# Depthwise convolution of the conformer block: tap work for the last two channel blocks moved from the vector engine to the tensor engine

A Trainium2 kernel in raw Bass, reviewed for correctness before it was run.

## The reference

~~~python
import math
import jax
import jax.numpy as jnp
from jax import lax
import numpy as np
D_MODEL = 1024
BATCH = 1
SEQ = 1024
DEPTH = 2
GRID_W = 64
CTX_LEN = 256
N_MIXERS = 2
MIXER_MLA = 0
MIXER_CONV = 1
N_A = (DEPTH + 1) // 2
N_B = DEPTH // 2
MLA_HEADS = 8
Q_LORA = 384
KV_LORA = 128
NOPE_DIM = 128
ROPE_DIM = 64
V_DIM = 128
QK_DIM = NOPE_DIM + ROPE_DIM
ROPE_THETA = 10000.0
Q_BLOCK = 128
CONV_WIDTH = 31
FFN_DIM = 2816
FFN_CONV_WIDTH = 3
EPS = 1e-6
kernel_name = "hybrid_mla_conformer_dit_block"
def rmsnorm(x, g):
    xf = x.astype(jnp.float32)
    y = xf * lax.rsqrt(jnp.mean(xf * xf, axis=-1, keepdims=True) + EPS)
    return y.astype(x.dtype) * g
def layernorm(x, g, b):
    xf = x.astype(jnp.float32)
    mu = jnp.mean(xf, axis=-1, keepdims=True)
    var = jnp.mean(jnp.square(xf - mu), axis=-1, keepdims=True)
    y = (xf - mu) * lax.rsqrt(var + EPS)
    return y.astype(x.dtype) * g + b
def modulate(h, shift, scale):
    return h * (1 + scale) + shift
def depthwise_conv(x, w):
    k, ch = w.shape
    pad = (k - 1) // 2
    return lax.conv_general_dilated(
        x, w[:, None, :].astype(x.dtype), window_strides=(1,), padding=[(pad, pad)],
        dimension_numbers=("NWC", "WIO", "NWC"), feature_group_count=ch)
def rope_tables(seq_len):
    rows = seq_len // GRID_W
    row = jnp.repeat(jnp.arange(rows, dtype=jnp.float32), GRID_W)
    col = jnp.tile(jnp.arange(GRID_W, dtype=jnp.float32), rows)
    n = ROPE_DIM // 4
    inv = ROPE_THETA ** (-jnp.arange(n, dtype=jnp.float32) / n)
    ang_r = row[:, None] * inv
    ang_c = col[:, None] * inv
    ang = jnp.concatenate([ang_r, ang_r, ang_c, ang_c], axis=-1)
    return jnp.cos(ang), jnp.sin(ang)
def apply_rope_2d(x, cos, sin):
    xf = x.astype(jnp.float32)
    xs = xf.reshape(xf.shape[:-1] + (2, 2, ROPE_DIM // 4))
    rot = jnp.stack([-xs[..., 1, :], xs[..., 0, :]], axis=-2).reshape(xf.shape)
    out = xf * cos[None, :, None, :] + rot * sin[None, :, None, :]
    return out.astype(x.dtype)
def mla_project(h, w_dqkv, g_q, w_uq, g_kv, w_ukv, cos, sin, with_q):
    b, l, _ = h.shape
    if with_q:
        d = h @ w_dqkv
        cq, dkv = d[..., :Q_LORA], d[..., Q_LORA:]
    else:
        dkv = h @ w_dqkv[:, Q_LORA:]
    ckv, kr = dkv[..., :KV_LORA], dkv[..., KV_LORA:]
    kv = (rmsnorm(ckv, g_kv) @ w_ukv).reshape(b, l, MLA_HEADS, NOPE_DIM + V_DIM)
    k_nope, v = kv[..., :NOPE_DIM], kv[..., NOPE_DIM:]
    kr = kr[:, :, None, :]
    if cos is not None:
        kr = apply_rope_2d(kr, cos, sin)
    k = jnp.concatenate([k_nope, jnp.broadcast_to(kr, (b, l, MLA_HEADS, ROPE_DIM))], axis=-1)
    q = None
    if with_q:
        q = (rmsnorm(cq, g_q) @ w_uq).reshape(b, l, MLA_HEADS, QK_DIM)
        q_nope, q_rope = q[..., :NOPE_DIM], q[..., NOPE_DIM:]
        if cos is not None:
            q_rope = apply_rope_2d(q_rope, cos, sin)
        q = jnp.concatenate([q_nope, q_rope], axis=-1)
    return q, k, v
def mla_mixer(h_lat, h_ctx, w_dqkv, g_q, w_uq, g_kv, w_ukv, w_o, cos, sin, ctx_out):
    b, s, _ = h_lat.shape
    scale = 1.0 / math.sqrt(QK_DIM)
    q_lat, k_lat, v_lat = mla_project(h_lat, w_dqkv, g_q, w_uq, g_kv, w_ukv, cos, sin, True)
    q_ctx, k_ctx, v_ctx = mla_project(h_ctx, w_dqkv, g_q, w_uq, g_kv, w_ukv, None, None, ctx_out)
    k_all = jnp.concatenate([k_ctx, k_lat], axis=1).astype(jnp.float32)
    v_all = jnp.concatenate([v_ctx, v_lat], axis=1).astype(jnp.float32)
    n_blk = s // Q_BLOCK
    qb = q_lat.reshape(b, n_blk, Q_BLOCK, MLA_HEADS, QK_DIM).transpose(1, 0, 2, 3, 4)
    def attend_block(q_blk):
        sc = jnp.einsum("bqhd,bkhd->bhqk", q_blk.astype(jnp.float32), k_all) * scale
        p = jax.nn.softmax(sc, axis=-1)
        return jnp.einsum("bhqk,bkhd->bqhd", p, v_all).astype(q_blk.dtype)
    o = lax.map(attend_block, qb)
    o = o.transpose(1, 0, 2, 3, 4).reshape(b, s, MLA_HEADS * V_DIM)
    y_lat = o @ w_o
    y_ctx = None
    if ctx_out:
        sc = jnp.einsum("bqhd,bkhd->bhqk", q_ctx.astype(jnp.float32),
                        k_ctx.astype(jnp.float32)) * scale
        p = jax.nn.softmax(sc, axis=-1)
        oc = jnp.einsum("bhqk,bkhd->bqhd", p, v_ctx.astype(jnp.float32)).astype(h_ctx.dtype)
        y_ctx = oc.reshape(oc.shape[0], oc.shape[1], MLA_HEADS * V_DIM) @ w_o
    return y_lat, y_ctx
def conformer_conv(h, w_pw1, b_pw1, w_dw, b_dw, g_ln, b_ln, w_pw2, b_pw2):
    u = h @ w_pw1 + b_pw1
    a, g = jnp.split(u, 2, axis=-1)
    u = a * jax.nn.sigmoid(g)
    u = depthwise_conv(u, w_dw) + b_dw
    u = jax.nn.silu(layernorm(u, g_ln, b_ln))
    return u @ w_pw2 + b_pw2
def conv_ffn(h, w_up, w_dw, b_dw, w_down):
    u = depthwise_conv(h @ w_up, w_dw) + b_dw
    gate, val = jnp.split(u, 2, axis=-1)
    return (jax.nn.silu(gate) * val) @ w_down
def setup_inputs(seed: int = 0) -> dict:
    key = jax.random.key(seed)
    ks = iter(jax.random.split(key, 40))
    f32 = jnp.float32
    D = D_MODEL
    def nrm(shape, scale):
        return jax.random.normal(next(ks), shape, f32) * scale
    def gain(shape):
        return 1.0 + nrm(shape, 0.05)
    return {
        "x": nrm((BATCH, SEQ, D), 1.0),
        "c": nrm((BATCH, D), 1.0),
        "ctx": nrm((BATCH, CTX_LEN, D), 1.0),
        "c_ctx": nrm((D,), 1.0),
        "w_mod": nrm((DEPTH, D, 6 * D), 0.5 * D ** -0.5),
        "b_mod": nrm((DEPTH, 6 * D), 0.01),
        "g_pre_mix": gain((DEPTH, D)),
        "g_post_mix": gain((DEPTH, D)),
        "g_pre_ffn": gain((DEPTH, D)),
        "g_post_ffn": gain((DEPTH, D)),
        "mla_w_dqkv": nrm((N_A, D, Q_LORA + KV_LORA + ROPE_DIM), D ** -0.5),
        "mla_g_q": gain((N_A, Q_LORA)),
        "mla_w_uq": nrm((N_A, Q_LORA, MLA_HEADS * QK_DIM), Q_LORA ** -0.5),
        "mla_g_kv": gain((N_A, KV_LORA)),
        "mla_w_ukv": nrm((N_A, KV_LORA, MLA_HEADS * (NOPE_DIM + V_DIM)), KV_LORA ** -0.5),
        "mla_w_o": nrm((N_A, MLA_HEADS * V_DIM, D), (MLA_HEADS * V_DIM) ** -0.5),
        "cv_w_pw1": nrm((N_B, D, 2 * D), D ** -0.5),
        "cv_b_pw1": nrm((N_B, 2 * D), 0.01),
        "cv_w_dw": nrm((N_B, CONV_WIDTH, D), CONV_WIDTH ** -0.5),
        "cv_b_dw": nrm((N_B, D), 0.01),
        "cv_g_ln": gain((N_B, D)),
        "cv_b_ln": nrm((N_B, D), 0.01),
        "cv_w_pw2": nrm((N_B, D, D), D ** -0.5),
        "cv_b_pw2": nrm((N_B, D), 0.01),
        "ffn_w_up": nrm((DEPTH, D, 2 * FFN_DIM), D ** -0.5),
        "ffn_w_dw": nrm((DEPTH, FFN_CONV_WIDTH, 2 * FFN_DIM), FFN_CONV_WIDTH ** -0.5),
        "ffn_b_dw": nrm((DEPTH, 2 * FFN_DIM), 0.01),
        "ffn_w_down": nrm((DEPTH, FFN_DIM, D), FFN_DIM ** -0.5),
    }
def reference(x, c, ctx, c_ctx, w_mod, b_mod, g_pre_mix, g_post_mix, g_pre_ffn, g_post_ffn,
              mla_w_dqkv, mla_g_q, mla_w_uq, mla_g_kv, mla_w_ukv, mla_w_o,
              cv_w_pw1, cv_b_pw1, cv_w_dw, cv_b_dw, cv_g_ln, cv_b_ln, cv_w_pw2, cv_b_pw2,
              ffn_w_up, ffn_w_dw, ffn_b_dw, ffn_w_down):
    seq_len = x.shape[1]
    cos, sin = rope_tables(seq_len)
    x_lat, x_ctx = x, ctx
    for i in range(DEPTH):
        kind = i % N_MIXERS
        j = i // N_MIXERS
        ctx_out = any(l % N_MIXERS == MIXER_MLA for l in range(i + 1, DEPTH))
        need_ctx = ctx_out or kind == MIXER_MLA
        m_lat = jnp.split((jax.nn.silu(c) @ w_mod[i] + b_mod[i])[:, None, :], 6, axis=-1)
        h_lat = modulate(rmsnorm(x_lat, g_pre_mix[i]), m_lat[0], m_lat[1])
        h_ctx, m_ctx = None, None
        if need_ctx:
            m_ctx = jnp.split(jax.nn.silu(c_ctx) @ w_mod[i] + b_mod[i], 6, axis=-1)
            h_ctx = modulate(rmsnorm(x_ctx, g_pre_mix[i]), m_ctx[0], m_ctx[1])
        if kind == MIXER_MLA:
            y_lat, y_ctx = mla_mixer(h_lat, h_ctx, mla_w_dqkv[j], mla_g_q[j], mla_w_uq[j],
                                     mla_g_kv[j], mla_w_ukv[j], mla_w_o[j], cos, sin, ctx_out)
        else:
            conv_args = (cv_w_pw1[j], cv_b_pw1[j], cv_w_dw[j], cv_b_dw[j], cv_g_ln[j],
                         cv_b_ln[j], cv_w_pw2[j], cv_b_pw2[j])
            y_lat = conformer_conv(h_lat, *conv_args)
            y_ctx = conformer_conv(h_ctx, *conv_args) if ctx_out else None
        x_lat = x_lat + m_lat[2] * rmsnorm(y_lat, g_post_mix[i])
        h = modulate(rmsnorm(x_lat, g_pre_ffn[i]), m_lat[3], m_lat[4])
        x_lat = x_lat + m_lat[5] * rmsnorm(
            conv_ffn(h, ffn_w_up[i], ffn_w_dw[i], ffn_b_dw[i], ffn_w_down[i]), g_post_ffn[i])
        if ctx_out:
            x_ctx = x_ctx + m_ctx[2] * rmsnorm(y_ctx, g_post_mix[i])
            hc = modulate(rmsnorm(x_ctx, g_pre_ffn[i]), m_ctx[3], m_ctx[4])
            x_ctx = x_ctx + m_ctx[5] * rmsnorm(
                conv_ffn(hc, ffn_w_up[i], ffn_w_dw[i], ffn_b_dw[i], ffn_w_down[i]), g_post_ffn[i])
    return x_lat
_drawn_inputs = setup_inputs
def setup_inputs(seed=0):
    import zlib
    import numpy as np
    out = dict(_drawn_inputs(seed))
    spreads = {}
    factors = {'g_pre_mix': 3.317,
     'g_post_mix': 2.821,
     'g_post_ffn': 2.79,
     'mla_g_q': 8.0,
     'mla_g_kv': 3.296,
     'cv_b_pw1': 30.586,
     'cv_b_dw': 22.934,
     'cv_g_ln': 3.549,
     'cv_b_ln': 38.613,
     'cv_b_pw2': 28.891,
     'ffn_b_dw': 8.0}
    for name, (base, spread) in spreads.items():
        noise = np.random.default_rng([zlib.crc32(name.encode()), seed]).standard_normal(out[name].shape)
        drawn = base * np.exp(spread * noise) if base else spread * noise
        out[name] = jnp.asarray(drawn.astype(out[name].dtype))
    for name, factor in factors.items():
        out[name] = (out[name] * factor).astype(out[name].dtype)
    return out
~~~

## The kernel before

This version passed the check below.

Parts that the change does not touch are left out, as marked.

~~~python
import math
from contextlib import ExitStack
import concourse.bass as bass
from concourse import mybir
P = 128
D = 1024
L = 1024
CTX = 256
KEYS = L + CTX
CB = D // P
HALF = 512
HEADS = 8
ROPE = 64
GRID_W = 64
NKB = KEYS // P
QLORA_B = 3
TAPS = 31
PAD = TAPS // 2
FB = 22
MAIN = FB - 3
EPS = 1e-6
SCALE = 1.0 / math.sqrt(192.0)
U_DQKV, U_HEAD, U_WO = 0, 5, 13
U_FFN = (21, 111)
U_PW1, U_PW2 = 87, 103
UNITS = 177
M_DQKV, M_WO, M_PW1, M_PW2 = 0, 5, 266, 286
M_FFN = (21, 302)
W_WO, W_PW1, W_PW2 = 13, 248, 264
W_FFN = (21, 272)
V_C, V_CCTX, V_BMOD = 0, 8, 16
V_PREMIX, V_POSTMIX, V_PREFFN, V_POSTFFN = 112, 128, 144, 160
V_GQ, V_GKV, V_BPW1, V_WDW, V_BDW, V_GLN, V_BLN, V_BPW2 = 176, 179, 180, 196, 444, 452, 460, 468
V_FW, V_FB = 476, 740
NV = 828
C_MOD, C_MODX, C_SC, C_EPS, C_MX, C_NM, C_RS, C_RI, C_GV, C_AV, C_AX, C_STD, C_RSTD = (
    0, 96, 112, 128, 129, 137, 145, 153, 161, 169, 177, 185, 195)
C_DSH = 205
C_WS = 209
NC_SMALL = C_WS + 15 * 8
MODS = 6 * CB
N_MOD, N_SCALE, N_SHIFT, N_A, N_B, N_KV, N_Q = 0, 0, 32, 64, 80, 96, 106
HALF_TAPS = TAPS // 2 + 1
PE_TAPS, PE_TAPS_LAST = 10, HALF_TAPS - 1
F_A, F_T, F_RT, F_ACCX, F_RAW, F_SQ, F_ACC, F_MD, F_END = 0, 8192, 10240, 11520, 11776, 13824, 15872, 16896, 19968
F_LATSQ = 5632
R_H, R_W, R_G = 19968, 36352, 44544
R_MOD0, R_KRW = 44544, 50688
R_CQ, R_K0, R_V0, R_V1, R_K1, R_PT, R_CKV, R_KR, R_Q = 19968, 26112, 28672, 31232, 33792, 40448, 44544, 47104, 49664
SPARE = 52736
REGIONS = (("low", 0, 15872), ("set", 15872, 19968), ("acts", 19968, 36352), ("weights", 36352, 44544), ("high", 44544, 53760))
T_1, T_2, T_3 = 15872, 44544, 48640
RING, ACC_Y, ACC_X, DIAG = 8192, 10240, 10752, 11264
X_RES, X_RES_LATE = (15872, 44544), 0
SIG, CONV_SUM, TAP_DIAGS, CONV_U, CONV_ACC = 8192, 10240, 15872, 28160, 31360
NEXT_H = (44544, 19968)
S_1, S_6, S_5, S_7, U_G, U_V, MAIN_T, SUMS = 0, 512, 1024, 1536, 2048, 3072, 4096, 6144
FIRST_T, FIRST_SUMS = 8192, (10240, 10752, 11264, SPARE)
PRODUCTS = (("gate", 0, "a"), ("s2", 1, "b"), ("s1", 2, "c"), ("s3", 3, "b"), ("gate", 4, "a"), ("s4", 5, "c"), ("val", 6, "b"))
BANKS = ({"a": 5, "c": 6, "b": 7}, {"a": 1, "c": 2, "b": 3})
# ... lines 61 to 97 left out
LAND = landings()
# ... lines 99 to 138 left out
SQ_INDEX, SQ_FREED, SQ_SUMS, STAT_BEFORE = squares()
T_BASE = {key: CB * n for n, key in enumerate([(0, 0), (0, 1), (1, 0), (1, 1), ("ln", 0), ("ln", 1), (2, 0), (2, 1)])}
# ... lines 141 to 156 left out
def build(nc, xT, ctxT, units, modw, vecs, ident_d, fold_d, cs_d, outT):
    F32, F32R = mybir.dt.float32, mybir.dt.float32r
    ALU, ACT, AX = mybir.AluOpType, mybir.ActivationFunctionType, mybir.AxisListType
    MUL, ADD, SUB = ALU.mult, ALU.add, ALU.subtract
    xs_d = nc.dram_tensor("residual", (CB, P, L), F32, kind="Internal").ap()
    os_d = nc.dram_tensor("heads_out", (HEADS, P, L), F32, kind="Internal").ap()
    g_d = nc.dram_tensor("gated", (FB, P, L), F32, kind="Internal").ap()
    with ExitStack() as ctx:
        F, R = {}, {}
        for name, at, end in REGIONS:
            if at:
                with nc.sbuf_tensor(f"{name}_f32r", [P, end - at], F32R) as R[at]:
                    pass
            F[at] = ctx.enter_context(nc.sbuf_tensor(name, [P, end - at], F32))
        V = ctx.enter_context(nc.sbuf_tensor("vectors", [P, NV], F32))
        S = ctx.enter_context(nc.sbuf_tensor("small", [P, NC_SMALL], F32))
        ones = ctx.enter_context(nc.sbuf_tensor("ones", [P, P], F32))
        ident = ctx.enter_context(nc.sbuf_tensor("ident", [P, P], F32))
        PS = ctx.enter_context(nc.psum_tensor("psum", [P, 8 * HALF], F32))
        def sem(name):
            return ctx.enter_context(nc.semaphore(name))
# ... lines 178 to 196 left out
        ht_ready, h_act, h_hi, h_lo = sem("ht_ready"), sem("h_act"), sem("h_hi"), sem("h_lo")
        latent_in, mmx_done, lat_scaled, lat_hi, lat_lo = (
            sem("latent_in"), sem("mmx_done"), sem("lat_scaled"), sem("lat_hi"), sem("lat_lo"))
        pj_done, pj_free, pj_t, pj_hi, fold_done = sem("pj_done"), sem("pj_free"), sem("pj_t"), sem("pj_hi"), sem("fold_done")
        s_done, s_max, s_free, p_ready = sem("s_done"), sem("s_max"), sem("s_free"), sem("p_ready")
        tp_done, tp_hi, tp_lo, pt_free, o_free = sem("tp_done"), sem("tp_hi"), sem("tp_lo"), sem("pt_free"), sem("o_free")
        o_stored = [sem(f"o_stored{s}") for s in range(2)]
        blk_in = [sem(f"blk_in{k}") for k in range(CB)]
        y_out, sq_new, sq_added, sq_one = sem("y_out"), sem("sq_new"), sem("sq_added"), sem("sq_one")
        stat_sums, stat_std, stat_diag, stat_rt = sem("stat_sums"), sem("stat_std"), sem("stat_diag"), sem("stat_rt")
        y_scaled, x_new, x_pool, x_out, t_new, t_hi, t_lo, t_act, centred = (
            sem("y_scaled"), sem("x_new"), sem("x_pool"), sem("x_out"), sem("t_new"), sem("t_hi"), sem("t_lo"), sem("t_act"), sem("centred"))
        b_new, b_pool, b_hi, b_lo = sem("b_new"), sem("b_pool"), sem("b_hi"), sem("b_lo")
        s_new, s1_out, u_new, c22_new, c_new = sem("s_new"), sem("s1_out"), sem("u_new"), sem("c22_new"), sem("c_new")
        tap_mid, tap_g, tap_v, silu_g, g_new, g_out, g_hi, g_lo = (
            sem("tap_mid"), sem("tap_g"), sem("tap_v"), sem("silu_g"), sem("g_new"), sem("g_out"), sem("g_hi"), sem("g_lo"))
        sig_ready, u_ready, diag_in, start_in, taps_done, conv_done, conv_free, conv_sum = (
            sem("sig_ready"), sem("u_ready"), sem("diag_in"), sem("start_in"), sem("taps_done"), sem("conv_done"), sem("conv_free"), sem("conv_sum"))
        ws_ready, u_even = sem("ws_ready"), sem("u_even")
        dve_chain, pool_chain = sem("dve_chain"), sem("pool_chain")
        def region(at, n):
            return next(start for _, start, end in REGIONS if start <= at and at + n <= end)
        def f(at, n=L):
            start = region(at, n)
            return F[start][:, at - start:at - start + n]
        def r(at, n=L):
            start = region(at, n)
            return R[start][:, at - start:at - start + n]
        def A(k):
            return f(F_A + k * L)
        def h(k, part, half=None):
            at = R_H + part * CB * L + k * L
            return r(at) if half is None else r(at + half * HALF, HALF)
        def A_half(k, half):
            return f(F_A + k * L + half * HALF, HALF)
        def ring(n):
            return f(RING + (n % 4) * HALF, HALF)
# ... lines 234 to 237 left out
        def dq_raw(u):
            return f(F_RAW + u * L if u < 2 else F_MD + (u - 2) * L)
        def w(slot, part, at=0, n=L):
            base = R_W + slot * 2 * L if not isinstance(slot, int) or slot < 4 else R_KRW
            return r(base + part * L + at, n)
        def sq(n):
            return f(F_ACC) if n in (0, CB) else f((F_SQ if n < CB else F_LATSQ) + (n + 1) % 2 * L)
        def two(b):
            return PS[:, b * HALF:(b + 2) * HALF]
        def pair(m):
            return PS[:, (m % 2) * 2 * HALF:(m % 2 + 1) * 2 * HALF]
        def bank(b, n=HALF, at=0):
            return PS[:, b * HALF + at:b * HALF + at + n]
        RT_POST, RT_PRE, STAT = bank(1), bank(7), 3
        RT, RTX, RTKV = PS[:, 4 * HALF:6 * HALF], bank(6, CTX), PS[:, 2 * HALF:2 * HALF + KEYS]
        CQ, CKV, KRT = [f(F_A + k * L) for k in range(3)], f(3072, KEYS), f(4352, KEYS)
        ROWS = f(F_RT)
        def tap_diag(i, t):
            return f(TAP_DIAGS + ((i % 2) * PE_TAPS + t) * P, P)
        def pe_taps(i):
            return PE_TAPS if i < CB - 1 else PE_TAPS_LAST
        def scale_w(k, n=1):
            return f(R_H + k * L, n * L)
        def shift_w(k):
            return f(R_MOD0 + k * L)
        def mod_acc_at(t):
            return f(SPARE) if t % 3 == 1 else f(F_MD + 2 * L)
        def conv_out(i):
            return bank(4 + i % 2)
        def tap(t, i):
            return V[:, V_WDW + t * CB + i:V_WDW + t * CB + i + 1]
        def tap_sum(j, i):
            return S[:, C_WS + j * CB + i:C_WS + j * CB + i + 1] if j < HALF_TAPS - 1 else tap(TAPS - 1, i)
        def gate_banks(i):
            return two(6 if i == 1 else 2)
        def value_banks(i):
            return two(4 if i == 1 else 6 * (i % 2))
        def unit(at):
            return [[r(at + part * L + k * P, P) for part in range(2)] for k in range(CB)]
# ... lines 277 to 280 left out
        def next_h(k, part, half):
            return r(NEXT_H[half] + part * 4 * L + k * HALF, HALF)
        def T(t, k, part):
            if t == 4:
# ... lines 285 to 304 left out
        FOLD = f(F_ACCX, P)
        CS, ROPET, OST = f(F_SQ), [f(F_SQ + L + i * HALF, HALF) for i in range(2)], [f(F_ACC + i * HALF, HALF) for i in range(2)]
        UO, UE, UV = [[f(CONV_U + (3 * s + n) * (HALF + 16), HALF + 16) for s in range(2)] for n in range(3)]
        TAP_E, TAP_O, TAP_V = [[f(CONV_ACC + (3 * s + n) * (HALF + 8), HALF + 1 if n == 0 else HALF) for s in range(2)] for n in range(3)]
        VS, KS = [R_V0, R_V1], [R_K0, R_K1]
# ... lines 310 to 314 left out
        KP = [(0, HALF), (HALF, HALF), (2 * HALF, CTX)]
        PIECES = [("q", 0, HALF), ("qr", 0, HALF), ("k", *KP[0]), ("k", *KP[2]), ("k", *KP[1]),
                  ("q", HALF, HALF), ("qr", HALF, HALF)] + [("v", a, n) for a, n in KP]
        PIECES_AT = [[5], [6], [7, 8], [9]], [[0], [1, 2], [3, 4], []]
        TURNS = [[0, 1], [2, 3, 4], [5, 6], [7, 8, 9]]
        WEIGHS = [[7, 8, 9], [0, 1], [2, 3, 4], [5, 6]]
# ... lines 321 to 336 left out
        def _(sp):
            sp.dma_start(V[:, :], vecs).then_inc(small_in, 16)
            sp.dma_start(ident[:, :], ident_d).then_inc(small_in, 16)
            for j in range(CB // 2):
                sp.dma_start(scale_w(2 * j, 2).rearrange("p (k n) -> p k n", k=2),
# ... lines 342 to 353 left out
            def load_unit(kind, n, u):
                slot = LAND[kind, n][0]
                sp.dma_start(raw(slot), units[u]).then_inc(raw_in[slot], 16)
            def load_units(first, last):
                for u in range(first, last):
                    wait(sp, w_lo, u - 1)
                    load_unit("unit", u, u)
# ... lines 361 to 470 left out
            for n in range(CB):
                sp.wait_ge(w_lo, W_PW1 + 2 * CB + n - 3)
                load_unit("pw2", n, U_PW2 + n)
            sp.wait_ge(conv_done, CB)
            sp.wait_ge(x_out, 16 * 32)
            load_residual(2, 0)
# ... lines 477 to 486 left out
        def _(pool):
# ... lines 488 to 511 left out
            def add_square(b, half, c, k):
# ... lines 513 to 517 left out
                if k == 1:
                    if STAT_BEFORE[b, half, c]:
                        pool.wait_ge(stat_sums, STAT_BEFORE[b, half, c])
                    first = ring(SQ_INDEX[b, half, c, 0])
                else:
                    pool.wait_ge(sq_added, n_added[0])
                    first = acc
                pool.tensor_tensor(acc, first, ring(n), ADD).then_inc(sq_added, 1)
                n_added[0] += 1
            def mixer(b):
# ... lines 528 to 591 left out
        def _(act):
            n_h, n_stat, n_square = [0], [0], [0]
            def copy(out, in_, scale=1.0):
                return act.activation(out, in_, ACT.Copy, scale=scale)
            def raw_count(u):
                return 16 * ((u - U_HEAD) // 2 + 1)
            def split(u):
# ... lines 599 to 608 left out
                elif u >= U_WO + 2:
                    act.wait_ge(pt_free, 4 + 16 * NKB)
                copy(r(mixer_at(u - U_WO), L) if u >= U_WO else w(slot_of(u), 0), src).then_inc(w_hi, 1)
            def square_full(n, src):
                wait(act, sq_used, n - 2 if n < CB else n - 3)
# ... lines 614 to 628 left out
            act.wait_ge(rows_done, 1)
            copy(ROWS[0:2, 0:HALF], PS[0:2, 0:HALF]).then_inc(row_out, 1)
            for k in range(CB):
                act.wait_ge(x_in[k // 2], 16)
# ... lines 633 to 647 left out
            def latent(k):
                act.wait_ge(mm_done, M_DQKV + k + 1)
                copy(CQ[k], pair(k)).then_inc(mm_free, 1)
                act.wait_ge(mm_free, M_DQKV + k + 1)
                square_full(CB + k, CQ[k])
# ... lines 653 to 663 left out
            act.wait_ge(mm_done, M_DQKV + 4)
            copy(CKV[:, CTX:], pair(1)).then_inc(mm_free, 1)
            std(N_Q, QLORA_B * P, CB, 3)
            act.wait_ge(mmx_done, 2)
            copy(CKV[:, 0:CTX], bank(6, CTX)).then_inc(latent_in, 1)
            copy(KRT[:, 0:CTX], bank(6, CTX, CTX)).then_inc(latent_in, 1)
            act.wait_ge(mm_free, M_DQKV + 4)
            act.wait_ge(latent_in, 1)
# ... lines 672 to 674 left out
            for k in range(QLORA_B):
                act.wait_ge(lat_scaled, k + 1)
                act.wait_ge(h_used, k + 1)
                copy(r(R_CQ + k * L), CQ[k]).then_inc(lat_hi, 1)
            act.wait_ge(lat_scaled, QLORA_B + 1)
            copy(r(R_CKV, KEYS), CKV).then_inc(lat_hi, 1)
            act.wait_ge(kr_folded, 1)
            copy(r(R_KR, CTX), bank(5, CTX)).then_inc(lat_hi, 1)
            act.wait_ge(kr_folded, 2)
            copy(r(R_KR + CTX), pair(0)).then_inc(lat_hi, 1)
            def piece_hi(head, par, i):
                kind, start, width = PIECES[i]
# ... lines 687 to 690 left out
                src = bank(6 + i % 2, width)
                copy(piece_at(kind, par, start, width, 0), src).then_inc(pj_hi, 1)
            def head_unit(head, c, i):
                act.wait_ge(raw_in[(c + 1) % 2], 16 * i + raw_count(U_HEAD + c + 1))
                if isinstance(head, int) and head == 0:
                    act.wait_ge(mm_done, M_DQKV + 2)
                else:
                    act.wait_ge(pj_done, 10 * head)
                copy(w((c + 1) % 2, 0), raw((c + 1) % 2)).then_inc(w_hi, 1)
            def exps(n, par, s):
                act.wait_ge(s_max, 4 * n + (s + 1))
                c = (par % 2) * 4 + s
                act.activation(Pt(par, s), PS[:, 0:KEYS], ACT.Exp, bias=S[:, C_NM + c:C_NM + c + 1], scale=SCALE,
                               accum_out=S[:, C_RS + c:C_RS + c + 1]).then_inc(s_free, 1)
            def tp_copy(n, par, kb):
                kbn = NKB * par + kb
                act.wait_ge(tp_done, NKB * n + (kb + 1))
                act.wait_ge(pt_free, NKB * n + (kb + 1))
                copy(r(R_PT + (kbn % 4) * L, HALF), bank(3 + kbn % 2)).then_inc(tp_hi, 1)
            def out_copy(n, par, head):
                act.wait_ge(pt_free, NKB * n + (4 + NKB))
                half = par % 2
                act.wait_ge(o_stored[half], 16 * head + 16)
                copy(OST[half], bank(5)).then_inc(o_free, 1)
                act.wait_ge(o_free, n + 2)
                act.dma_start(os_d[head, :, half * HALF:(half + 1) * HALF], OST[half]).then_inc(o_stored[half], 16)
# ... lines 717 to 748 left out
            def head_hi(k):
                act.wait_ge(blk_in[k], 16)
                copy(h(k, 0), A(k)).then_inc(h_hi, 1)
            for p in PIECES_AT[1]:
                for q in p:
# ... lines 754 to 767 left out
            def unit_hi(kind, n, at, sem_, free):
                slot, landed = LAND[kind, n]
                act.wait_ge(raw_in[slot], landed)
                act.wait_ge(sem_, free)
                copy(r(at), raw(slot)).then_inc(w_hi, 1)
            def square(src, b, half, c, k, **bias):
                n = SQ_INDEX[b, half, c, k]
# ... lines 775 to 780 left out
            def std_half():
                n_stat[0] += 1
                act.wait_ge(stat_sums, n_stat[0])
                at = 4 * (n_stat[0] % 2)
                act.activation(S[:, C_STD + at:C_STD + at + 4], bank(STAT, 4, 2 * at), ACT.Sqrt, scale=1.0 / D,
                               bias=S[:, C_EPS:C_EPS + 1]).then_inc(stat_std, 1)
            def y_block(b, half, k, src, bias=None):
                if bias is None:
                    square(src, b, half, "y", k)
                    copy(A_half(k, half), src).then_inc(y_out, 1)
                else:
                    by = V[:, bias + k:bias + k + 1]
# ... lines 793 to 839 left out
            def ffn(layer, b):
                j0, m0, wv, wb = FB * layer, MAIN * layer, V_FW + layer * 6 * FB, V_FB + layer * 2 * FB
                shift = col(C_MOD + layer * MODS + 3 * CB)
                def mid(j, val, src):
# ... lines 844 to 848 left out
                    c = j + FB * val
                    act.activation(f(at), src, ACT.Identity, scale=V[:, wv + 2 * FB + c:wv + 2 * FB + c + 1],
                                   bias=V[:, wb + c:wb + c + 1]).then_inc(tap_mid, 1)
                def silu(j):
# ... lines 853 to 855 left out
                def combined(t, k):
# ... lines 857 to 865 left out
                    else:
                        copy(dst, src).then_inc(b_hi, 1)
                def op_hi(p, i):
                    what = PRODUCTS[i][0]
# ... lines 870 to 877 left out
                    act.wait_ge(mm_done, op_slot_free(layer, p, i))
                    copy(r(R_W + op_slot(p, i) * L, HALF), src).then_inc(w_hi, 1)
                def down_hi(turn, j):
                    i, (s, landed, at) = FB * turn + j, dn_landing(layer, dn_item(turn, j))
                    act.wait_ge(dn_in[s], landed)
                    act.wait_ge(mm_done, dn_slot_free(layer, i))
                    copy(r(R_W + dn_slot(i) * L, HALF), f(F_RAW + at, HALF)).then_inc(w_hi, 1)
                def gated_hi(turn, j):
                    s, landed, at = dn_landing(layer, dn_item(turn, j) + 1)
# ... lines 887 to 889 left out
                    else:
                        act.wait_ge(mm_done, op_done(layer, MAIN - 1, 0 if j < 4 else 2 if j < 8 else 4 if j < 12 else 5 if j < 16 else 6))
                    copy(g_at(j, 0), f(F_RAW + at, HALF)).then_inc(g_hi, 1)
                for k in range(4):
                    combined(1, k)
# ... lines 895 to 908 left out
                for p in range(MAIN):
# ... lines 910 to 921 left out
                    def part(i, dst, which):
                        act.wait_ge(mm_done, op_done(layer, p, i))
                        copy(f(dst, HALF), bank(bk[which])).then_inc(s1_out, 1)
                    if more:
                        op_hi(p + 1, 0)
# ... lines 927 to 1003 left out
                t_part(1, 1, k, next_h(k, 0, 1), col(C_MOD + MODS)(k))
            def sigmoid(i):
                act.wait_ge(mm_done, M_PW1 + 2 * i + 6)
                wait(act, u_ready, i)
                act.activation(f(SIG), gate_banks(i), ACT.Sigmoid,
                               bias=V[:, V_BPW1 + CB + i:V_BPW1 + CB + i + 1]).then_inc(sig_ready, 1)
            def weights_for(i):
                for q in (2 * i + 4, 2 * i + 5):
                    if q < 2 * CB:
                        unit_hi("pw1", q, R_W + q % 4 * 2 * L, mm_done, M_PW1 + q + 1)
                    elif q < 2 * CB + 4:
                        unit_hi("pw2", q - 2 * CB, R_W + q % 4 * 2 * L, mm_done, M_PW1 + q + 1)
            for i in range(2):
                sigmoid(i)
                weights_for(i)
            act.wait_ge(t_lo, T_BASE[1, 1] + CB)
            for i in range(CB):
                if i >= 2:
                    act.wait_ge(conv_done, i - 1)
                if i == 0:
                    act.wait_ge(ws_ready, 1)
                for n in range(pe_taps(i)):
                    act.activation(tap_diag(i, n), ident[:, :], ACT.Copy, scale=tap_sum(HALF_TAPS - pe_taps(i) + n, i)).then_inc(diag_in, 1)
                act.wait_ge(u_ready, i + 1)
                wait(act, taps_done, 2 * (i - 1))
                wait(act, conv_free, i - 1)
                copy(TAP_E[i % 2], UE[i % 2][:, 0:HALF + 1], tap(0, i)).then_inc(start_in, 1)
                copy(TAP_O[i % 2], UO[i % 2][:, 0:HALF], tap(1, i)).then_inc(start_in, 1)
                copy(TAP_V[i % 2], UV[i % 2][:, 0:HALF], tap_sum(0, i)).then_inc(start_in, 1)
                if 2 <= i + 1 < CB:
                    sigmoid(i + 1)
                    weights_for(i + 1)
            for n in range(4, CB):
                unit_hi("pw2", n, mixer_at(n), mm_done, M_PW1 + 20)
            n_stat[0] += 1
            act.wait_ge(stat_sums, n_stat[0])
            act.activation(S[:, C_STD:C_STD + CB], bank(STAT, CB, N_A), ACT.Copy, scale=1.0 / D).then_inc(stat_std, 1)
            def centred_square(half, k):
                act.wait_ge(centred, CB * half + k + 1)
                square(A_half(k, half), "ln", half, "x", k)
            def norm_part(half, k):
                act.wait_ge(t_new, T_BASE["ln", half] + k + 1)
                act.activation(A_half(k, half), A_half(k, half), ACT.Silu, bias=V[:, V_BLN + k:V_BLN + k + 1]).then_inc(t_act, 1)
                act.wait_ge(t_act, CB * half + k + 1)
                copy(h(k, 0, half), A_half(k, half)).then_inc(t_hi, 1)
            for k in range(CB):
                centred_square(0, k)
# ... lines 1051 to 1064 left out
        def _(dve):
# ... lines 1066 to 1072 left out
            def add_square(n):
                first = n in (1, CB + 1)
                dve.wait_ge(sq_ready, n + 1)
                if not first:
                    dve.wait_ge(sq_used, n - 1 if n < CB else n - 2)
                dve.tensor_tensor(f(F_ACC), f(F_ACC), sq(n), ADD).then_inc(sq_used, 1)
            def diagonals(at, src, n):
                dve.tensor_tensor(f(at, n * P).rearrange("p (c n) -> p c n", c=n),
                                  ident[:, :].unsqueeze(1).to_broadcast([P, n, P]),
                                  S[:, src:src + n].unsqueeze(2).to_broadcast([P, n, P]), MUL).then_inc(diag_ready, 1)
                n_diag[0] += 1
# ... lines 1084 to 1305 left out
            def half_diagonal(at, src):
                dve.tensor_tensor(f(at, HALF).rearrange("p (c n) -> p c n", c=4), ident[:, :].unsqueeze(1).to_broadcast([P, 4, P]),
                                  S[:, src:src + 4].unsqueeze(2).to_broadcast([P, 4, P]), MUL).then_inc(stat_diag, 1)
            def gains(g_post, gate, g_pre=None, scale=None):
                gain(C_GV, g_post, gate, 0)
                if g_pre is not None:
                    gain(C_AV, g_pre, scale, 1)
            def renew(b, half, k):
                dve.scalar_tensor_tensor(out=A_half(k, half), in0=A_half(k, half), scalar=S[:, C_GV + k:C_GV + k + 1], in1=RT_POST,
# ... lines 1315 to 1502 left out
            for s in range(2):
                chain(dve.memset(UO[s][:, 0:7], 0.0))
                chain(dve.memset(UO[s][:, 7 + HALF:], 0.0))
                chain(dve.memset(UE[s][:, 0:8], 0.0))
                chain(dve.memset(UE[s][:, 8 + HALF:], 0.0))
            pairs = V[:, V_WDW:V_WDW + (TAPS - 1) * CB].rearrange("p (j r i) -> p r j i", r=2, i=CB)
            dve.tensor_tensor(S[:, C_WS:C_WS + (HALF_TAPS - 1) * CB].rearrange("p (j i) -> p j i", i=CB), pairs[:, 0], pairs[:, 1],
                              ADD).then_inc(ws_ready, 1)
            t_blocks(1, 1, next_h, C_MOD + MODS)
            def gated_block(i):
                dve.wait_ge(sig_ready, i + 1)
                if i >= 2:
                    dve.wait_ge(conv_done, i - 1)
                at = CONV_U + 3 * (i % 2) * (HALF + 16)
                apart = f(at + 7, HALF + 17 + HALF)
                halves = bass.AP(tensor=apart.tensor, offset=apart.offset, ap=[apart.ap[0], [1, HALF], [HALF + 17, 2]])
                dve.scalar_tensor_tensor(out=halves, in0=value_banks(i).rearrange("p (m r) -> p m r", r=2),
                                         scalar=V[:, V_BPW1 + i:V_BPW1 + i + 1],
                                         in1=f(SIG).rearrange("p (m r) -> p m r", r=2), op0=ADD, op1=MUL).then_inc(u_even, 1)
                dve.wait_ge(u_even, i + 1)
                dve.tensor_tensor(UV[i % 2][:, 0:HALF + 15], UO[i % 2][:, 0:HALF + 15], UE[i % 2][:, 1:HALF + 16], ADD).then_inc(u_ready, 1)
                for q in (2 * i + 4, 2 * i + 5):
                    if q < 2 * CB:
                        unit_lo("pw1", q, R_W + q % 4 * 2 * L)
                    elif q < 2 * CB + 4:
                        unit_lo("pw2", q - 2 * CB, R_W + q % 4 * 2 * L)
            def tokens(i, odd):
                return A(i).rearrange("p (m r) -> p r m", r=2)[:, odd]
            def conv_finish(i):
                dve.wait_ge(conv_done, i + 1)
                dve.scalar_tensor_tensor(out=tokens(i, 1), in0=conv_out(i), scalar=V[:, V_BDW + i:V_BDW + i + 1], in1=TAP_V[i % 2],
                                         op0=ADD, op1=ADD).then_inc(conv_free, 1)
                dve.wait_ge(conv_free, i + 1)
                if i == 0:
                    chain(dve.tensor_copy(f(CONV_SUM), A(i)))
                elif i < CB - 2:
                    chain(dve.tensor_tensor(f(CONV_SUM), f(CONV_SUM), A(i), ADD))
                elif i == CB - 2:
                    dve.tensor_tensor(f(CONV_SUM), f(CONV_SUM), A(i), ADD).then_inc(conv_sum, 1)
            gated_block(0)
            gated_block(1)
            for i in range(CB):
                dve.wait_ge(start_in, 3 * i + 3)
                even, odd, both = TAP_E[i % 2], TAP_O[i % 2], TAP_V[i % 2]
                for j in range(1, HALF_TAPS):
                    chain.lag(dve.scalar_tensor_tensor(out=even, in0=UE[i % 2][:, j:j + HALF + 1], scalar=tap(2 * j, i), in1=even, op0=MUL, op1=ADD))
                    if j < HALF_TAPS - 1:
                        chain.lag(dve.scalar_tensor_tensor(out=odd, in0=UO[i % 2][:, j:j + HALF], scalar=tap(2 * j + 1, i), in1=odd, op0=MUL, op1=ADD))
                    if j < HALF_TAPS - pe_taps(i):
                        chain.lag(dve.scalar_tensor_tensor(out=both, in0=UV[i % 2][:, j:j + HALF], scalar=tap_sum(j, i), in1=both, op0=MUL, op1=ADD))
                    if j == 6 and i:
                        conv_finish(i - 1)
                        if i + 1 < CB:
                            gated_block(i + 1)
                dve.wait_ge(dve_chain, chain.n)
                chain(dve.tensor_tensor(both, both, odd, SUB))
                dve.scalar_tensor_tensor(out=tokens(i, 0), in0=even[:, 0:HALF], scalar=V[:, V_BDW + i:V_BDW + i + 1], in1=odd,
                                         op0=ADD, op1=ADD).then_inc(taps_done, 1)
                dve.tensor_tensor(both, both, even[:, 1:HALF + 1], SUB).then_inc(taps_done, 1)
                dve.wait_ge(taps_done, 2 * i + 2)
            conv_finish(CB - 1)
            for n in range(4, CB):
                unit_lo("pw2", n, mixer_at(n))
            n_stat[0] += 1
            dve.wait_ge(stat_std, n_stat[0])
            for half in range(2):
                half_diagonal(RING + half * HALF, C_STD + half * 4)
                n_rt[0] += 1
            def centre(half, k):
                dve.tensor_tensor(A_half(k, half), A_half(k, half), bank(1 + 4 * half), SUB).then_inc(centred, 1)
            def norm_rest(half, k):
                dve.wait_ge(t_hi, T_BASE["ln", half] + k + 1)
                dve.tensor_tensor(h(k, 1, half), A_half(k, half), h(k, 0, half), SUB).then_inc(t_lo, 1)
            def norm_block(half, k):
# ... lines 1577 to 1612 left out
        def _(pe):
            n_h, n_diag, n_stat, n_rt, n_mm = [0], [0], [0], [0], [M_WO]
            def three(out, w_parts, x_parts, first, last, continued=False):
                (wh, wl), (xh, xl) = w_parts, x_parts
                pe.matmul(out, wl, xh, start=first, stop=False, skip_group_check=continued)
                pe.matmul(out, wh, xl, start=False, stop=False, skip_group_check=continued)
                return pe.matmul(out, wh, xh, start=False, stop=last, skip_group_check=continued)
            def col_sums(src, at, first, last, n=CB, b=7):
                for c in range(n):
                    mm = pe.matmul(bank(b, 1, at + c), f(src + c * P, P), ones[:, 0:1],
                                   start=first and c == 0, stop=last and c == n - 1)
                return mm
            def spread(n=CB, src=F_RT, b=4):
# ... lines 1626 to 1678 left out
            for c in range(CB):
                mm = pe.transpose(bank(6, 2, N_SCALE + 2 * c), ROWS[0:2, c * P:(c + 1) * P], ident[0:2, 0:2])
            mm.then_inc(cols_out, 1)
            pe.wait_ge(sq_used, CB - 1)
# ... lines 1683 to 1770 left out
            def turn(n, par, kb):
# ... lines 1772 to 1775 left out
                for s in range(4):
                    mm = pe.transpose(bank(3 + kbn % 2, P, s * P), Pt(par, s)[:, kb * P:(kb + 1) * P], ident[:, :])
                mm.then_inc(tp_done, 1)
            def weigh(n, par, kb, head):
# ... lines 1780 to 1857 left out
            def mixer(b, w0, m0):
# ... lines 1859 to 1891 left out
                for n in range(CB):
# ... lines 1893 to 1902 left out
                    if n == 3:
                        stat_cols(b, 0, "x")
            def prologue(b, w0, ats, first, second, evacuated):
                for q in range(4):
                    pe.wait_ge(w_lo, w0 + q + 1)
                    pe.wait_ge(y_out, 16 * b + CB + evacuated + q)
                    for k in range(CB):
                        if q == 0:
                            pe.wait_ge(t_lo, T_BASE[b, 0] + k + 1)
                        mm = unit_block(bank(2 * q), ats[q], k, first(k))
                        if q == 0 and k == 2:
                            pe.wait_ge(y_out, 16 * b + 2 * CB)
# ... lines 1915 to 2013 left out
                if blocks[0] == 0:
                    n_stat[0] += 1
                at = 8 * (n_stat[0] % 2)
                for k in blocks:
                    n = SQ_INDEX["ln", half, "x", k]
                    pe.wait_ge(sq_new, n + 1)
                    for q in range(4):
                        mm = pe.matmul(bank(STAT, 1, at + q), ring(n)[:, q * P:(q + 1) * P], ones[:, 0:1],
                                       start=k + q == 0, stop=k == CB - 1 and q == 3)
                    mm.then_inc(stat_sums if k == CB - 1 else sq_one, 1)
            mixer(0, W_WO, M_WO)
            ffn(0, 1)
            assert n_mm[0] == M_PW1
            prologue(1, W_PW1, [R_W + q * 2 * L for q in range(4)], next_halves(0), next_halves(1), 1)
            def conv(i):
                pe.wait_ge(u_ready, max(i, 1) + 1)
                if i >= 2:
                    pe.wait_ge(conv_free, i - 1)
                pe.wait_ge(diag_in, PE_TAPS * i + pe_taps(i))
                n = pe_taps(i)
                for t in range(n):
                    j = HALF_TAPS - n + t
                    mm = pe.matmul(conv_out(i), tap_diag(i, t), UV[i % 2][:, j:j + HALF], start=t == 0, stop=t == n - 1)
                mm.then_inc(conv_done, 1)
            conv(0)
            for i in range(1, CB):
                if i + 1 < CB:
                    for q in (2 * i + 2, 2 * i + 3):
                        pe.wait_ge(w_lo, W_PW1 + q + 1)
                        if q % 2:
                            pe.wait_ge(sig_ready, 1 if i == 1 else i + 1)
                        elif i == 2:
                            pe.wait_ge(sig_ready, 2)
                        else:
                            pe.wait_ge(u_ready, i)
                        out = 2 if q % 2 else 6 * ((i + 1) % 2)
                        for half in range(2):
                            x = next_halves(half)
                            for k in range(CB):
                                mm = unit_block(bank(out + half), R_W + q % 4 * 2 * L, k, x(k))
                        group_done(mm)
                conv(i)
            assert n_mm[0] == M_PW2
            pe.wait_ge(conv_sum, 1)
            n_stat[0] += 1
            col_sums(CONV_SUM, N_A, True, False, b=STAT)
            pe.wait_ge(conv_free, CB)
            col_sums(F_A + (CB - 1) * L, N_A, False, True, b=STAT).then_inc(stat_sums, 1)
            for half in range(2):
                stat_spread(bank(1 + 4 * half), RING + half * HALF)
            ln_sums(0, range(CB))
            ln_sums(1, range(3))
            stat_spread(bank(7))
            ln_sums(1, range(3, 5))
            mixer(2, W_PW2, M_PW2)
            ffn(1, 3)
            pe.wait_ge(y_out, 16 * 4)
            stat_cols(3, 1, "y")
            stat_spread(RT_POST)
def rope_tables(np):
    quarter = ROPE // 4
# ... lines 2075 to 2079 left out
    sign = np.tile(np.repeat(np.array([-1.0, 1.0], np.float32), quarter), 2)[:, None]
# ... lines 2081 to 2111 left out
def kernel(**inputs):
# ... lines 2113 to 2117 left out
    arrays = {
# ... lines 2119 to 2124 left out
        "fold": np.tile(np.eye(ROPE, dtype=np.float32), (2, 2)),
# ... lines 2126 to 2128 left out
    args = [nc.dram_tensor(n, a.shape, mybir.dt.float32, kind="ExternalInput").ap() for n, a in arrays.items()]
    out = nc.dram_tensor("out_t", (CB, P, L), mybir.dt.float32, kind="ExternalOutput").ap()
# ... lines 2131 to 2134 left out
~~~

## The change

The 31-tap depthwise convolution is split into even, odd and combined token streams, with part of the combined stream done on the tensor engine as matmuls by diagonal tap matrices. The change gives channel block 6 the 15 tensor-engine taps that only block 7 had. For block 7 it also moves the whole odd stream there, as 15 diagonal matmuls summed in PSUM bank 2. The new diagonals reuse space that the second half of the pw1 input leaves free, so the vector engine has a shorter tail before the layer norm.

~~~diff
--- before.py
+++ after.py
@@ -211,9 +211,9 @@
         tap_mid, tap_g, tap_v, silu_g, g_new, g_out, g_hi, g_lo = (
             sem("tap_mid"), sem("tap_g"), sem("tap_v"), sem("silu_g"), sem("g_new"), sem("g_out"), sem("g_hi"), sem("g_lo"))
         sig_ready, u_ready, diag_in, start_in, taps_done, conv_done, conv_free, conv_sum = (
             sem("sig_ready"), sem("u_ready"), sem("diag_in"), sem("start_in"), sem("taps_done"), sem("conv_done"), sem("conv_free"), sem("conv_sum"))
-        ws_ready, u_even = sem("ws_ready"), sem("u_even")
+        ws_ready, u_even, odd_in, odd_done = sem("ws_ready"), sem("u_even"), sem("odd_in"), sem("odd_done")
         dve_chain, pool_chain = sem("dve_chain"), sem("pool_chain")
         def region(at, n):
             return next(start for _, start, end in REGIONS if start <= at and at + n <= end)
         def f(at, n=L):
@@ -252,11 +252,15 @@
         RT, RTX, RTKV = PS[:, 4 * HALF:6 * HALF], bank(6, CTX), PS[:, 2 * HALF:2 * HALF + KEYS]
         CQ, CKV, KRT = [f(F_A + k * L) for k in range(3)], f(3072, KEYS), f(4352, KEYS)
         ROWS = f(F_RT)
         def tap_diag(i, t):
-            return f(TAP_DIAGS + ((i % 2) * PE_TAPS + t) * P, P)
+            first = i % 2 * (PE_TAPS if i < CB - 2 else PE_TAPS_LAST)
+            return f(TAP_DIAGS + (first + t) * P, P)
         def pe_taps(i):
-            return PE_TAPS if i < CB - 1 else PE_TAPS_LAST
+            return PE_TAPS if i < CB - 2 else PE_TAPS_LAST
+        def odd_diag(j):
+            return f(NEXT_H[1] + j * P, P)
+        ODD_SUM = bank(2)
         def scale_w(k, n=1):
             return f(R_H + k * L, n * L)
         def shift_w(k):
             return f(R_MOD0 + k * L)
@@ -1018,18 +1022,23 @@
                 weights_for(i)
             act.wait_ge(t_lo, T_BASE[1, 1] + CB)
             for i in range(CB):
                 if i >= 2:
-                    act.wait_ge(conv_done, i - 1)
+                    act.wait_ge(conv_done, i - 1 if i < CB - 2 else CB - 2)
                 if i == 0:
                     act.wait_ge(ws_ready, 1)
                 for n in range(pe_taps(i)):
                     act.activation(tap_diag(i, n), ident[:, :], ACT.Copy, scale=tap_sum(HALF_TAPS - pe_taps(i) + n, i)).then_inc(diag_in, 1)
+                if i == CB - 1:
+                    act.wait_ge(mm_done, M_PW1 + 20)
+                    for j in range(HALF_TAPS - 1):
+                        act.activation(odd_diag(j), ident[:, :], ACT.Copy, scale=tap(2 * j + 1, i)).then_inc(odd_in, 1)
                 act.wait_ge(u_ready, i + 1)
                 wait(act, taps_done, 2 * (i - 1))
                 wait(act, conv_free, i - 1)
                 copy(TAP_E[i % 2], UE[i % 2][:, 0:HALF + 1], tap(0, i)).then_inc(start_in, 1)
-                copy(TAP_O[i % 2], UO[i % 2][:, 0:HALF], tap(1, i)).then_inc(start_in, 1)
+                if i < CB - 1:
+                    copy(TAP_O[i % 2], UO[i % 2][:, 0:HALF], tap(1, i)).then_inc(start_in, 1)
                 copy(TAP_V[i % 2], UV[i % 2][:, 0:HALF], tap_sum(0, i)).then_inc(start_in, 1)
                 if 2 <= i + 1 < CB:
                     sigmoid(i + 1)
                     weights_for(i + 1)
@@ -1541,21 +1550,23 @@
                     dve.tensor_tensor(f(CONV_SUM), f(CONV_SUM), A(i), ADD).then_inc(conv_sum, 1)
             gated_block(0)
             gated_block(1)
             for i in range(CB):
-                dve.wait_ge(start_in, 3 * i + 3)
-                even, odd, both = TAP_E[i % 2], TAP_O[i % 2], TAP_V[i % 2]
+                dve.wait_ge(start_in, 3 * i + 3 if i < CB - 1 else 3 * i + 2)
+                even, odd, both = TAP_E[i % 2], TAP_O[i % 2] if i < CB - 1 else ODD_SUM, TAP_V[i % 2]
                 for j in range(1, HALF_TAPS):
                     chain.lag(dve.scalar_tensor_tensor(out=even, in0=UE[i % 2][:, j:j + HALF + 1], scalar=tap(2 * j, i), in1=even, op0=MUL, op1=ADD))
-                    if j < HALF_TAPS - 1:
+                    if j < HALF_TAPS - 1 and i < CB - 1:
                         chain.lag(dve.scalar_tensor_tensor(out=odd, in0=UO[i % 2][:, j:j + HALF], scalar=tap(2 * j + 1, i), in1=odd, op0=MUL, op1=ADD))
                     if j < HALF_TAPS - pe_taps(i):
                         chain.lag(dve.scalar_tensor_tensor(out=both, in0=UV[i % 2][:, j:j + HALF], scalar=tap_sum(j, i), in1=both, op0=MUL, op1=ADD))
                     if j == 6 and i:
                         conv_finish(i - 1)
                         if i + 1 < CB:
                             gated_block(i + 1)
                 dve.wait_ge(dve_chain, chain.n)
+                if i == CB - 1:
+                    dve.wait_ge(odd_done, 1)
                 chain(dve.tensor_tensor(both, both, odd, SUB))
                 dve.scalar_tensor_tensor(out=tokens(i, 0), in0=even[:, 0:HALF], scalar=V[:, V_BDW + i:V_BDW + i + 1], in1=odd,
                                          op0=ADD, op1=ADD).then_inc(taps_done, 1)
                 dve.tensor_tensor(both, both, even[:, 1:HALF + 1], SUB).then_inc(taps_done, 1)
@@ -2028,14 +2039,19 @@
             def conv(i):
                 pe.wait_ge(u_ready, max(i, 1) + 1)
                 if i >= 2:
                     pe.wait_ge(conv_free, i - 1)
-                pe.wait_ge(diag_in, PE_TAPS * i + pe_taps(i))
+                pe.wait_ge(diag_in, sum(map(pe_taps, range(i + 1))))
                 n = pe_taps(i)
                 for t in range(n):
                     j = HALF_TAPS - n + t
                     mm = pe.matmul(conv_out(i), tap_diag(i, t), UV[i % 2][:, j:j + HALF], start=t == 0, stop=t == n - 1)
                 mm.then_inc(conv_done, 1)
+            def conv_odd():
+                pe.wait_ge(odd_in, HALF_TAPS - 1)
+                for j in range(HALF_TAPS - 1):
+                    mm = pe.matmul(ODD_SUM, odd_diag(j), UO[(CB - 1) % 2][:, j:j + HALF], start=j == 0, stop=j == HALF_TAPS - 2)
+                mm.then_inc(odd_done, 1)
             conv(0)
             for i in range(1, CB):
                 if i + 1 < CB:
                     for q in (2 * i + 2, 2 * i + 3):
@@ -2052,8 +2068,9 @@
                             for k in range(CB):
                                 mm = unit_block(bank(out + half), R_W + q % 4 * 2 * L, k, x(k))
                         group_done(mm)
                 conv(i)
+            conv_odd()
             assert n_mm[0] == M_PW2
             pe.wait_ge(conv_sum, 1)
             n_stat[0] += 1
             col_sums(CONV_SUM, N_A, True, False, b=STAT)
~~~

## The check

The check is the build for the chip, then a run in the instruction-level simulator with its race detector on. The run must end, and the outputs must be finite and agree with the reference within bounds. The ways it can end:

A. it passes
B. a data race: two accesses to the same memory (SBUF, PSUM or DRAM) that nothing orders, a PSUM bank conflict among them
C. a semaphore race: a wait that different increments can meet, or an increment or clear that is not ordered with a wait and can change what the wait sees
D. deadlock or hang: instructions wait on each other for ever, whether the build finds the cycle, the simulator stops, or the run times out
E. NaN or inf turns up in an output or on the way
F. wrong values: finite, but they differ from the reference by more than the check allows
G. a read of memory that was never written or still holds another tile's data, or an access out of bounds
H. the build refuses the kernel: no space, an operand or instruction that the hardware rules do not allow, or a check of the builder such as low-precision accumulation
I. the chip stops the program with an error

## The review, before the run

**Tap diagonals.** Blocks 6 and 7 use slots 0–14 and 15–29. The end is 15872 + 30·128 = 19712, inside the "set" region, which ends at 19968. Blocks 0–5 use slots 0–9 and 10–19. Block 6 overwrites slots of conv(4) and conv(5), and block 7 overwrites slots 15–19 of conv(5). ACT waits `conv_done` ≥ 6 for both, which covers this. `load_residual(2, 0)` lands at 15872 only after `conv_done` ≥ 8. Safe.

**Counts.** `diag_in` reaches 60 after block 5, then 75 and 90. `sum(map(pe_taps, range(i + 1)))` gives the same numbers. `start_in` is 21 after block 6, and block 7 adds two, so 3·7+2 = 23 is right. `odd_in` counts 15 and `odd_done` counts 1. Safe.

**Odd diagonals.** They occupy 19968–21888, over `next_h` of half 1. ACT waits `mm_done` ≥ `M_PW1 + 20`, that is 8 prologue groups plus 12 loop groups, so every pw1 read is over. The earlier DVE reads are covered by the `t_lo` wait ahead of the loop. Later writes to `h(k, 0, half)` follow `stat_sums`, which PE raises after `conv_odd`. Safe.

**Bank 2.** Unit 15 writes block 7's gate into banks 2 and 3, and sigmoid(7) reads them. conv(7) waits `u_ready` ≥ 8, and gated_block(7) raises that after `sig_ready` ≥ 8. `conv_odd` comes after conv(7), so the read is over. DVE waits `odd_done` before reading `ODD_SUM`. It then waits `taps_done` ≥ 16 before conv_finish(7) raises `conv_free` to 8, and PE waits for that before the later mixer. Each DVE instruction has only one PSUM tensor input. Safe.

**Deadlock.** conv(5) does not need ACT's block 6. `conv_odd` needs only ACT's block-7 diagonals and conv(7), and conv(7) needs `conv_free` ≥ 6 from DVE trip 6. `conv_sum` is raised at `j == 6` of trip 7, before the `odd_done` wait. No cycle.

**Values.** The odd stream is the sum of `tap(2j+1)` times `UO[:, j:j+HALF]` for j = 0–14, which is what DVE computed. The reads end at column 526 of 528, and the padding is set to zero.

**The DVE accumulation in block 7 (least trusted).** Every tap goes through `chain.lag(...)`. The helper's body is not shown, but its argument has already been emitted when it runs, so any wait it adds comes after that instruction. The explicit `dve.wait_ge(dve_chain, chain.n)` after the loop implies that it leaves an instruction outstanding; a full wait would make that line redundant. The likely form increments and then waits for `n - 1`.

A lag of one was enough before. The tightest order was even, odd, even, odd, so the previous write of `even` was two instructions back. Block 6 still has that order: `both` drops out because `j < 16 - 15` is never true, but `odd` stays.

In block 7 `odd` is now skipped and `both` is skipped too. DVE issues even(1), even(2), even(3) and so on up to even(15). Each has `in1=even, out=even`, reading all 513 columns the instruction just before it writes. With a lag of one, even(2) may start when only the instruction before even(1) is known to be finished. Only `conv_finish(6)` at `j == 6` breaks the run.

Same-engine order does not close this. The Trainium skill's VectorE page says the DRAIN after an op does not make a read after write safe without a semaphore. The kernel follows that elsewhere, as in `dve.wait_ge(u_even, i + 1)` between two DVE instructions. The race detector should report the read and write of `TAP_E[1]`. A plain `chain` in block 7 would close it. Only a `lag` that already waits in full would make this safe.

Chances: A 14%, B 77%, C 2%, D 2%, E 0.5%, F 2%, G 1%, H 1%, I 0.5%.

Forecast: B.

## The result

The version failed with a data race.

~~~text
RaceCondition: Single-core race (core 0)
READ(acts) without proper synchronization with prior op WRITE(acts) which is DVE instruction #1544, but this READ is only synchronized with DVE instructions through #1543.
Prior Instruction I-10065 : DVE TensorScalarPtr wait:S[start_in]>=23 out=[dt.float32@acts_set+12952:[[16384, 128], [1, 513]]] in=[dt.float32@acts_set+10305:[[16384, 128], [1, 513]], dt.float32@vectors_set+219:[[828, 128], [1, 1]], dt.float32@acts_set+12952:[[16384, 128], [1, 513]]] op0=AluOpType.mult reverse0=False op1=AluOpType.add reverse1=False apply_transpose=False is_tensor_scalar_addr=False is_scalar_tensor_tensor=True is_tensor_tensor_scan=False negate_second_output=False  update:S[dve_chain]++1
Current Instruction I-10067 : DVE TensorScalarPtr wait:S[dve_chain]>=449 out=[dt.float32@acts_set+12952:[[16384, 128], [1, 513]]] in=[dt.float32@acts_set+10306:[[16384, 128], [1, 513]], dt.float32@vectors_set+235:[[828, 128], [1, 1]], dt.float32@acts_set+12952:[[16384, 128], [1, 513]]] op0=AluOpType.mult reverse0=False op1=AluOpType.add reverse1=False apply_transpose=False is_tensor_scalar_addr=False is_scalar_tensor_tensor=True is_tensor_tensor_scan=False negate_second_output=False  update:S[dve_chain]++1
~~~

## The repair

A later version passed the same check. Against the failing version:

~~~diff
--- before.py
+++ after.py
@@ -304,18 +304,19 @@
             return r(R_W + (j - 14) * L + part * HALF, HALF)
         def dn_raw(layer, d):
             return f(F_RAW + dn_landing(layer, d)[2], HALF)
         def x_res(b, half, k):
             return A_half(k, 0) if b % 2 and half else f(X_RES[b % 2] + k * HALF, HALF)
         FOLD = f(F_ACCX, P)
         CS, ROPET, OST = f(F_SQ), [f(F_SQ + L + i * HALF, HALF) for i in range(2)], [f(F_ACC + i * HALF, HALF) for i in range(2)]
         UO, UE, UV = [[f(CONV_U + (3 * s + n) * (HALF + 16), HALF + 16) for s in range(2)] for n in range(3)]
         TAP_E, TAP_O, TAP_V = [[f(CONV_ACC + (3 * s + n) * (HALF + 8), HALF + 1 if n == 0 else HALF) for s in range(2)] for n in range(3)]
+        EVEN_2 = f(CONV_ACC + 4 * (HALF + 8), HALF + 1)
         VS, KS = [R_V0, R_V1], [R_K0, R_K1]
         def Pt(n, s):
             return f(F_A + ((n % 2) * 4 + s) * KEYS, KEYS)
         def wait(engine, s, value):
             if not isinstance(value, int) or value > 0:
                 engine.wait_ge(s, value)
         KP = [(0, HALF), (HALF, HALF), (2 * HALF, CTX)]
         PIECES = [("q", 0, HALF), ("qr", 0, HALF), ("k", *KP[0]), ("k", *KP[2]), ("k", *KP[1]),
                   ("q", HALF, HALF), ("qr", HALF, HALF)] + [("v", a, n) for a, n in KP]
@@ -1032,18 +1033,20 @@
                     act.wait_ge(mm_done, M_PW1 + 20)
                     for j in range(HALF_TAPS - 1):
                         act.activation(odd_diag(j), ident[:, :], ACT.Copy, scale=tap(2 * j + 1, i)).then_inc(odd_in, 1)
                 act.wait_ge(u_ready, i + 1)
                 wait(act, taps_done, 2 * (i - 1))
                 wait(act, conv_free, i - 1)
                 copy(TAP_E[i % 2], UE[i % 2][:, 0:HALF + 1], tap(0, i)).then_inc(start_in, 1)
                 if i < CB - 1:
                     copy(TAP_O[i % 2], UO[i % 2][:, 0:HALF], tap(1, i)).then_inc(start_in, 1)
+                else:
+                    copy(EVEN_2, UE[i % 2][:, 1:HALF + 2], tap(2, i)).then_inc(start_in, 1)
                 copy(TAP_V[i % 2], UV[i % 2][:, 0:HALF], tap_sum(0, i)).then_inc(start_in, 1)
                 if 2 <= i + 1 < CB:
                     sigmoid(i + 1)
                     weights_for(i + 1)
             for n in range(4, CB):
                 unit_hi("pw2", n, mixer_at(n), mm_done, M_PW1 + 20)
             n_stat[0] += 1
             act.wait_ge(stat_sums, n_stat[0])
             act.activation(S[:, C_STD:C_STD + CB], bank(STAT, CB, N_A), ACT.Copy, scale=1.0 / D).then_inc(stat_std, 1)
@@ -1545,32 +1548,35 @@
                 if i == 0:
                     chain(dve.tensor_copy(f(CONV_SUM), A(i)))
                 elif i < CB - 2:
                     chain(dve.tensor_tensor(f(CONV_SUM), f(CONV_SUM), A(i), ADD))
                 elif i == CB - 2:
                     dve.tensor_tensor(f(CONV_SUM), f(CONV_SUM), A(i), ADD).then_inc(conv_sum, 1)
             gated_block(0)
             gated_block(1)
             for i in range(CB):
-                dve.wait_ge(start_in, 3 * i + 3 if i < CB - 1 else 3 * i + 2)
+                dve.wait_ge(start_in, 3 * i + 3)
                 even, odd, both = TAP_E[i % 2], TAP_O[i % 2] if i < CB - 1 else ODD_SUM, TAP_V[i % 2]
                 for j in range(1, HALF_TAPS):
-                    chain.lag(dve.scalar_tensor_tensor(out=even, in0=UE[i % 2][:, j:j + HALF + 1], scalar=tap(2 * j, i), in1=even, op0=MUL, op1=ADD))
+                    if i < CB - 1 or j > 1:
+                        into = EVEN_2 if i == CB - 1 and j % 2 else even
+                        chain.lag(dve.scalar_tensor_tensor(out=into, in0=UE[i % 2][:, j:j + HALF + 1], scalar=tap(2 * j, i), in1=into, op0=MUL, op1=ADD))
                     if j < HALF_TAPS - 1 and i < CB - 1:
                         chain.lag(dve.scalar_tensor_tensor(out=odd, in0=UO[i % 2][:, j:j + HALF], scalar=tap(2 * j + 1, i), in1=odd, op0=MUL, op1=ADD))
                     if j < HALF_TAPS - pe_taps(i):
                         chain.lag(dve.scalar_tensor_tensor(out=both, in0=UV[i % 2][:, j:j + HALF], scalar=tap_sum(j, i), in1=both, op0=MUL, op1=ADD))
                     if j == 6 and i:
                         conv_finish(i - 1)
                         if i + 1 < CB:
                             gated_block(i + 1)
                 dve.wait_ge(dve_chain, chain.n)
                 if i == CB - 1:
+                    chain(dve.tensor_tensor(even, even, EVEN_2, ADD))
                     dve.wait_ge(odd_done, 1)
                 chain(dve.tensor_tensor(both, both, odd, SUB))
                 dve.scalar_tensor_tensor(out=tokens(i, 0), in0=even[:, 0:HALF], scalar=V[:, V_BDW + i:V_BDW + i + 1], in1=odd,
                                          op0=ADD, op1=ADD).then_inc(taps_done, 1)
                 dve.tensor_tensor(both, both, even[:, 1:HALF + 1], SUB).then_inc(taps_done, 1)
                 dve.wait_ge(taps_done, 2 * i + 2)
             conv_finish(CB - 1)
             for n in range(4, CB):
                 unit_lo("pw2", n, mixer_at(n))
~~~

## Which parts matter

Each of these was run through the same check:

- only the part of the repair at lines 313 to 313 (from `VS, KS = [R_V0, R_V1], [R_K0, R_K1]`) of the failing version: failed with a data race, as before
- the repair without its part at lines 1041 to 1041 (from `copy(TAP_V[i % 2], UV[i % 2][:, 0:HALF], tap_sum(0, i)).then_inc(start`) of the failing version: deadlocked ("DeadlockException: Deadlock detected! / simulate(): machine quiescent with 46 timeline(s) still parked — deadlock: /   core 0 I-10065: parked on SemWait { wait: SyncWait { sync_type: semaphore, id: 235, ant_name: Some("start_in"), wait_mode: sem_ge_imm, wait_value: Some(24), wait_reg: None }, receive_overhead_ns: 7 }")
- the repair without its part at lines 1554 to 1557 (from `dve.wait_ge(start_in, 3 * i + 3 if i < CB - 1 else 3 * i + 2)`) of the failing version: failed with a data race, as before
- the repair without its part at lines 1568 to 1568 (from `dve.wait_ge(odd_done, 1)`) of the failing version: gave wrong values ("output 0 (1, 1024, 1024): relative error 8.737e-02 (under 2e-2 is asked for); farthest at (0, 866, 641): 2.6367721557617188 for 5.176994800567627")

## Why

The fault is in the vector engine's tap loop for the last channel block. The change guards the odd stream with `if j < HALF_TAPS - 1 and i < CB - 1:`, and that block issues no `both` step either, because `j < HALF_TAPS - pe_taps(i)` is `j < 1` and `j` starts at 1. Only `chain.lag(dve.scalar_tensor_tensor(out=even, ...))` is left. Consecutive vector instructions therefore read and write the same accumulator.

The message fits that place exactly. `TAP_E[1]` starts at 31360 + 3·520 = 32920. The region `acts` starts at 19968, which gives `acts_set+12952`. `UE[1]` starts at 28160 + 4·528 = 30272, or `acts` + 10304, so inputs at 10305 and 10306 are `j` = 1 and `j` = 2. The scalars 219 and 235 are 196 + 16 + 7 and 196 + 32 + 7, which are taps 2 and 4 of block 7. The prior write is even(1) of trip 7 and the current read is even(2).

The wait on even(2) is `dve_chain` >= 449. Between the last chained instruction of trip 6, `chain(dve.tensor_tensor(both, both, odd, SUB))`, and even(1) of trip 7, only two `taps_done` instructions are issued. A lag of one after even(1) asks for a count that trip 6 already reached. Nothing makes even(2) wait for even(1). The checker says so: the write is #1544 and the read is synchronized only through #1543.

Before the change, block 7 issued even, odd, even, odd. The last write of `even` was two instructions back, and a lag of one covered it. Later pairs in the failing trip have the same shape, except the pair `j` = 6, 7. There `conv_finish(CB - 2)` waits on `conv_free`, which the vector engine raises after even(6).

The repair restores an interleave. `EVEN_2` takes the place of `TAP_O[1]`, which block 7 leaves unused: 31360 + 4·520, with 513 columns inside the 520-column pitch. ACT seeds it with tap 2, and the vector loop starts at `j` = 2. Even `j` goes into `even` and odd `j` into `EVEN_2`, so each accumulator is touched every second instruction and a lag of one suffices again. This is a real ordering and does not merely silence the check.

The runs separate the roles:
- The definition of `EVEN_2` alone still raced.
- Without the loop part (1554 to 1557) the race returned, so that part is needed to remove the fault.
- Without the ACT seed the run deadlocked. `start_in` reaches only 7·3 + 2 = 23, and the vector engine waits for 24. The seed supports the loop.
- Without `chain(dve.tensor_tensor(even, even, EVEN_2, ADD))` the values were wrong, at 8.737e-02. Half the even taps were never added. This line is for correctness of the sum and does not concern the race.

A smaller repair would be a full wait after each even step of block 7, with plain `chain` in place of `chain.lag` (not run). It would give up the overlap.

The bodies of `chain` and `chain.lag` are left out. That plain `chain` waits in full is assumed. The lag of one in `chain.lag` is inferred from the wait value, from the message and from the repair that passed. Only the first racing pair is reported, so the later pairs are read from the code.

## On a chip

Not settled. The Trainium skill's VectorE page says that the drain between two vector instructions does not make a read after write safe, and it measured stale data for a `[P,1]` scalar operand and for a copy of the tail of a tile just written. This read covers the whole tile from column 0, a shape that page did not measure, so harm on a chip is possible by the rule but not shown.

## The review in hindsight

The review was right in cause and letter. The deciding step was to list what block 7 still issues: "DVE issues even(1), even(2), even(3) and so on up to even(15)." It then asked whether a lag of one covers a distance of one.

It inferred the hidden helper's behaviour from a printed line, the explicit `dve.wait_ge(dve_chain, chain.n)` after the loop, which a full wait would make needless. The message bears this out with a wait of 449 that does not reach even(1). The review also named the buffer, `TAP_E[1]`, and the one break in the run at `j == 6`.

Its count of 23 for `start_in` matches the wait on the prior instruction in the message. The places it closed (diagonals, bank 2, the `odd_in` and `odd_done` counts) are unchanged in the repair that passed. Its proposed fix, a plain `chain`, is not run.

## What to carry to other kernels

A wait that lags by one does not cover the instruction just issued. Check that another instruction counted by the same semaphore stands between two dependent uses of an accumulator, or that some other wait covers them. When work is moved from one engine to another, list the instructions left behind, trip by trip, and recount the distance between dependent ones. Same-engine program order does not replace a semaphore for a read after write on the vector engine. If the interleaved stream is gone, wait in full, or split the sum over two accumulators and add them after a full wait.
